# A change to a kernel

A Trainium2 kernel in Tile. Each change is traced through the code before it is run; then its result is given, and at the end why.

## The inputs

From the reference program:

~~~python
D_MODEL = 1024
BATCH = 1
SEQ = 512
DEPTH = 2
HEAD_DIM = 64
MIX_WIDTH = D_MODEL
ATT_Q_HEADS = (MIX_WIDTH // 2) // HEAD_DIM
ATT_KV_HEADS = 2
ATT_GROUP = ATT_Q_HEADS // ATT_KV_HEADS
ATT_WIDTH = ATT_Q_HEADS * HEAD_DIM
ATT_KV_WIDTH = ATT_KV_HEADS * HEAD_DIM
WINDOW = 128
BLOCK = 128
RWKV_HEADS = (MIX_WIDTH // 4) // HEAD_DIM
RWKV_WIDTH = RWKV_HEADS * HEAD_DIM
DECAY_LORA = 64
ICLR_LORA = 64
GATE_LORA = 128
RWKV_GN_EPS = 64e-5
CONV_WIDTH = MIX_WIDTH - ATT_WIDTH - RWKV_WIDTH
CONV_K = 3
ATT_PROJ_WIDTH = ATT_WIDTH + 2 * ATT_KV_WIDTH
RWKV_SIZES = (RWKV_WIDTH, RWKV_WIDTH, RWKV_WIDTH, DECAY_LORA, ICLR_LORA, GATE_LORA)
RWKV_PROJ_WIDTH = 3 * RWKV_WIDTH + DECAY_LORA + ICLR_LORA + GATE_LORA
CONV_PROJ_WIDTH = 3 * CONV_WIDTH
PROJ_WIDTH = ATT_PROJ_WIDTH + RWKV_PROJ_WIDTH + CONV_PROJ_WIDTH
D_FF = 2816
N_MOD = 9
EPS = 1e-6
GRID_W = 64
CTX_LEN = 256
D_MIX = D_MODEL
MLSTM_HEADS = 4
MLSTM_WIDTH = D_MIX // 2
MLSTM_HD = MLSTM_WIDTH // MLSTM_HEADS
def setup_inputs(seed=0):
    out = dict(first_inputs(seed))
    for name, value in second_inputs(seed + 1).items():
        if name != "x":
            out[name + "_2"] = value
    return out
def setup_inputs(seed=0):
    import zlib
    import numpy as np
    out = dict(_drawn_inputs(seed))
    spreads = {}
    factors = {'att_q_gain': 5.88,
     'att_k_gain': 6.168,
     'att_sinks': 10.823,
     'rwkv_w_w2': 8.0,
     'rwkv_a0': 2.925,
     'rwkv_a_w2': 3.176,
     'rwkv_gn_w': 2.806,
     'rwkv_gn_b': 8.0,
     'g_mlstm_norm_2': 12.375,
     'b_dw_2': 8.0,
     'g_conv_ln_2': 12.567,
     'b_conv_ln_2': 33.431,
     'g_post_mix_2': 2.802,
     'g_pre_mlp_2': 2.76,
     'g_post_mlp_2': 2.88}
    for name, (base, spread) in spreads.items():
        noise = np.random.default_rng([zlib.crc32(name.encode()), seed]).standard_normal(out[name].shape)
        drawn = base * np.exp(spread * noise) if base else spread * noise
        out[name] = __import__('jax').numpy.asarray(drawn.astype(out[name].dtype))
    for name, factor in factors.items():
        out[name] = (out[name] * factor).astype(out[name].dtype)
    return out
~~~

## The kernel

This version passes the check below. Parts that the changes do not touch are left out, as marked.

~~~python
import math
from contextlib import ExitStack
import numpy as np
import concourse.bass as bass
import concourse.tile as tile
from concourse import mybir
F32 = mybir.dt.float32
F32R = mybir.dt.float32r
BF16 = mybir.dt.bfloat16
I32 = mybir.dt.int32
AF = mybir.ActivationFunctionType
ALU = mybir.AluOpType
# ... lines 13 to 15 left out
T = 512
# ... lines 17 to 22 left out
GN_EPS = 64e-5
# ... lines 24 to 26 left out
for _l in range(DEPTH):
    _COLW += [(f"g_ffn1{_l}", 8), (f"g_mix{_l}", 8), (f"g_ffn2{_l}", 8), (f"b_ada{_l}", 72),
              (f"qg{_l}", 1), (f"kg{_l}", 1), (f"sink{_l}", 8), (f"mu{_l}", 8), (f"w0{_l}", 2),
              (f"a0{_l}", 2), (f"kk{_l}", 2), (f"ka{_l}", 2), (f"rk{_l}", 2), (f"gnw{_l}", 2),
# ... lines 31 to 52 left out
def _pack(i):
# ... lines 54 to 60 left out
    for l in range(DEPTH):
# ... lines 62 to 69 left out
        for key, name in (("w0", "rwkv_w0"), ("a0", "rwkv_a0"), ("kk", "rwkv_k_k"), ("ka", "rwkv_k_a"),
# ... lines 71 to 140 left out
    same = p[:, None] // 64 == p[None] // 64
# ... lines 142 to 158 left out
class Norm:
    def __init__(self, k, pool, tag, hs, n, gkey, sh, sc):
        self.k, self.pool, self.tag, self.hs, self.n, self.sh = k, pool, tag, hs, n, sh
        self.gs = k.small.tile([128, 8], F32, name="gs", tag="gs")
        k.nc.vector.scalar_tensor_tensor(self.gs, sc, 1.0, k.col(gkey, 0, 8), ALU.add, ALU.mult)
        self.X = None
    def __call__(self, acc, sl):
# ... lines 166 to 171 left out
        for j in range(8):
# ... lines 173 to 175 left out
            if j % 2:
                nc.scalar.activation(t, t, AF.Identity, bias=b, scale=g)
            else:
                nc.vector.tensor_scalar(t, t, g, b, ALU.mult, ALU.add)
            hi, lo = self.X[j]
            nc.scalar.copy(hi[:, sl], t)
            nc.vector.tensor_sub(lo[:, sl], t, hi[:, sl].bitcast(F32))
class Kernel:
# ... lines 184 to 190 left out
        self.wraw = pool("wraw", 2)
        self.whp = pool("whp", 4)
# ... lines 193 to 206 left out
    def col(self, key, j=0, n=1):
        o, w = _OFF[key]
        return self.cols[:, o + j:o + j + n]
# ... lines 210 to 225 left out
    def ada_piece(self, pool, src, b0, key, j0, cbs, names):
        nc = self.nc
        outs = [self.modp.tile([128, 8], F32, name=n, tag=n) for n in names]
        def step(j):
# ... lines 230 to 234 left out
            if j == 7:
                for ot in outs:
                    nc.vector.tensor_add(ot, ot, self.col(key, j0, 8))
# ... lines 238 to 255 left out
        raw = self.wraw.tile([128, 1024], F32, name="raw", tag="raw")
        nc.sync.dma_start(raw[:, :n], src)
        wh = self.whp.tile([128, 1024], F32R, name="wh", tag="wh")
# ... lines 259 to 264 left out
        wh, wl = W
# ... lines 266 to 271 left out
    def sweep(self, panels, segs, consume, head=0, tail=0, done=None):
# ... lines 273 to 280 left out
        groups = [(list(range(head)), segs)] if head else []
        groups += [([p], parts) for p in range(head, np_ - tail)]
        if tail:
            groups.append((list(range(np_ - tail, np_)), segs))
# ... lines 285 to 297 left out
    def split(self, hi, lo, src):
        self.nc.scalar.copy(hi, src)
        self.nc.vector.tensor_sub(lo, src, hi.bitcast(F32))
    def split_new(self, pool, src, tag, n=T, **k):
        hi = pool.tile([128, n], F32R, name=tag + "h", tag=tag, **k)
        lo = pool.tile([128, n], F32R, name=tag + "l", tag=tag, **k)
        self.split(hi, lo, src)
        return hi, lo
# ... lines 306 to 320 left out
    def stat(self, srcs, sel, n, pp):
# ... lines 322 to 324 left out
        pool, tag = pp
# ... lines 326 to 330 left out
    def spread(self, rs, n, w, pp, wp=None):
        nc = self.nc
        pool, tag = pp
        ps = pool.tile([128, 512], F32, name="spr", tag=tag)[:, :n]
        for j in range(n // 128):
            if w == 1:
                lhs = rs[:, j:j + 1].to_broadcast([128, 128])
            else:
                lhs = wp.tile([128, 128], F32, name="wide", tag="wide", bufs=1 if self.own else 2)
                nc.vector.tensor_copy(lhs.rearrange("p (w e) -> p w e", w=w),
                                      rs[:, j * w:(j + 1) * w].unsqueeze(2).to_broadcast([128, w, 128 // w]))
            nc.tensor.matmul(ps[:, j * 128:(j + 1) * 128], lhs, self.ident, start=True, stop=True)
        return ps
    def sq_add(self, acc, src, first):
        nc = self.nc
        if first:
            nc.scalar.activation(acc, src, AF.Square)
        else:
            t = self.tmp.tile([128, T], F32, name="sqt", tag="nt")[:, :src.shape[-1]]
            nc.scalar.activation(t, src, AF.Square)
            nc.vector.tensor_add(acc, acc, t)
    def rms_scale(self, acc, n):
        nc = self.nc
        pp = (self.pmx, "mx")
        st = self.stat([acc], self.meanc, n, pp)
        v = self.scratch("rsv")[:, :n // 128]
        nc.vector.tensor_scalar(v, st[:, :, 0], EPS, None, ALU.add)
        return self.spread(self.rsqrt(v), n, 1, pp)
    def group_rsqrt(self, sq, n, pp, mul, eps):
        st = self.stat([sq], self.c1[:, CI_HS:CI_HS + 2], n, pp)
        v = self.scratch("rsv")[:, :n // 64]
        st = st.rearrange("p j w -> p (j w)")
        if eps is None:
            self.nc.vector.tensor_scalar(v, st, mul, None, ALU.max)
        else:
            self.nc.vector.tensor_scalar(v, st, mul, eps, ALU.mult, ALU.add)
        return self.rsqrt(v)
    def sigmoid(self, dst, src, bias=0.0, scale=-1.0):
        nc = self.nc
        nc.scalar.activation(dst, src, AF.Exp, bias=bias, scale=scale)
        nc.vector.tensor_scalar(dst, dst, 1.0, None, ALU.add)
        nc.vector.reciprocal(dst, dst)
    def ffn(self, l, which, norm, gt, nxt, before=(), ada=()):
# ... lines 374 to 419 left out
    def attention(self, l, ap, Q, kn, v):
        nc = self.nc
        pp = (self.pmy, "my")
        def scales(z):
            sq = self.tmp.tile([128, T], F32, name="asq", tag="nt")
            nc.scalar.activation(sq, z, AF.Square)
            return self.group_rsqrt(sq, T, pp, 1.0 / 64, EPS)
        kg = self.small.tile([128, 1], F32, name="kg", tag="kg")
        nc.vector.tensor_mul(kg, self.col(f"kg{l}"), self.col(f"qg{l}"))
        sp = self.spread(scales(kn), T, 2, pp, ap)
        nc.vector.scalar_tensor_tensor(kn, kn, kg, sp, ALU.mult, ALU.mult)
# ... lines 431 to 437 left out
        for j in range(4):
# ... lines 439 to 443 left out
            for g in range(2):
                rows = slice(64 * g, 64 * g + 64)
                sink = self.col(f"sink{l}", j + 4 * g)
                for tp in range(2):
# ... lines 448 to 453 left out
                        nc.tensor.matmul(ps[:, i, (0 if qt else 128):], q[rows, qt * 128:(qt + 1) * 128],
                                         kn[rows, k0:(qt + 1) * 128], start=True, stop=True)
                    if tp == 0:
                        nc.vector.memset(s[:, 0, 0:128], -BIG)
                        nc.vector.tensor_add(s[:, 0, 128:], ps[:, 0, 128:], mask[:, 128:])
                        nc.vector.tensor_add(s[:, 1], ps[:, 1], mask)
                    else:
                        nc.vector.tensor_add(s, ps, mask.unsqueeze(1).to_broadcast([128, 2, 256]))
                    nc.vector.tensor_reduce(mx, s, AX.X, ALU.max)
                    sc = qs[:, 2 * tp:2 * tp + 2, g]
                    nm = ap.tile([128, 2], F32, name="anm", tag="anm", bufs=3)
                    nc.vector.tensor_mul(nm, mx, sc)
                    nc.vector.tensor_scalar(nm, nm, sink, -1.0, ALU.max, ALU.mult)
                    sm = ap.tile([128, 2, 2], F32, name="asm", tag="asm", bufs=3)
                    for i in range(2):
                        nc.scalar.activation(s[:, i], s[:, i], AF.Exp, bias=nm[:, i:i + 1],
                                             scale=sc[:, i:i + 1], accum_out=sm[:, 0, i:i + 1])
                    nc.scalar.activation(sm[:, 1], nm, AF.Exp, bias=sink)
                    nc.vector.tensor_add(sm[:, 0], sm[:, 0], sm[:, 1])
                    nc.vector.reciprocal(sm[:, 0], sm[:, 0])
                    for i in range(2):
                        nc.vector.tensor_scalar(s[:, i], s[:, i], sm[:, 0, i:i + 1], None, ALU.mult)
                    pt = self.pmy.tile([128, 2, 2, 128], F32, name="pt", tag="my")
                    for i in range(2):
                        for b in range(2):
                            if 2 * tp + i or b:
                                nc.tensor.transpose(pt[:, i, b, :], s[:, i, b * 128:(b + 1) * 128], self.ident)
                    ptt = ap.tile([128, 2, 2, 128], F32, name="ptt", tag="ptt", bufs=2)
                    lo = 0 if tp else 128
                    nc.scalar.copy(flat(ptt)[:, lo:], flat(pt)[:, lo:])
                    for i in range(2):
                        qt = 2 * tp + i
                        bs = [1] if qt == 0 else [0, 1]
                        for n_, b in enumerate(bs):
                            nc.tensor.matmul(po[rows, qt * 128:(qt + 1) * 128], vt[:, qt - 1 + b, rows],
                                             ptt[:, i, b, :], start=n_ == 0, stop=n_ == len(bs) - 1)
            nc.scalar.copy(q, po)
    def rwkv_lora(self, l, rp):
        nc = self.nc
        self.lora = rp.tile([128, 512], F32, name="lora", tag="lora")
        nc.sync.dma_start(self.lora, self.a["lora"][l])
        self.neg = rp.tile([128, 4], F32, name="neg", tag="neg")
        nc.vector.tensor_scalar(self.neg[:, 0:2], self.col(f"w0{l}", 0, 2), -1.0, None, ALU.mult)
        nc.vector.tensor_scalar(self.neg[:, 2:4], self.col(f"a0{l}", 0, 2), -1.0, None, ALU.mult)
        self.chm = rp.tile([128, 256], BF16, name="chm", tag="chm")
        nc.gpsimd.memset(self.chm, 1.0)
        nc.gpsimd.memset(self.chm.rearrange("p (c t) -> p c t", t=64)[:, :, 0:1], 0.0)
        self.idb = rp.tile([128, 64], F32, name="idb", tag="idb")
        for hd in range(2):
            hr = slice(64 * hd, 64 * hd + 64)
            nc.vector.tensor_copy(self.idb[hr], self.ident[hr, hr])
        self.SS = [None, None]
        self.mu1 = rp.tile([128, 8], F32, name="mu1", tag="mu1")
        nc.vector.tensor_scalar(self.mu1, self.col(f"mu{l}", 0, 8), -1.0, 1.0, ALU.mult, ALU.add)
    def shift(self, l, dst, ps, j, sl, last):
        nc = self.nc
        n = sl.stop - sl.start
        mu = self.col(f"mu{l}", j)
        nc.scalar.activation(dst[:, sl], ps, AF.Copy, scale=self.mu1[:, j:j + 1])
        c = sl.start
        nc.vector.scalar_tensor_tensor(dst[:, c + 1:sl.stop], ps[:, 0:n - 1], mu, dst[:, c + 1:sl.stop], ALU.mult, ALU.add)
        if c:
            nc.vector.scalar_tensor_tensor(dst[:, c:c + 1], last, mu, dst[:, c:c + 1], ALU.mult, ALU.add)
        if sl.stop < T:
            nc.scalar.copy(last, ps[:, n - 1:n])
    def rwkv_group(self, l, rp, P, p, hf):
        nc = self.nc
        N = 256
        lora, neg = self.lora, self.neg
        pp = (self.pmx, "mx")
        bd = self.c1[:, CI_BD:CI_BD + 128]
        C4 = lambda z: z.rearrange("p (c t) -> p c t", t=64)
        tl = lambda nm, bufs=2: rp.tile([128, N], F32, name=nm, tag=nm, bufs=bufs)
        ps = lambda nm: self.pmx.tile([128, 512], F32, name=nm, tag="mx")[:, :N]
        pc = slice(p * 128, (p + 1) * 128)
        r, k, v, wa, gd = (P[j][:, N * hf:N * hf + N] for j in (p, 2 + p, 4 + p, 6, 7))
        if p == 0:
            nc.scalar.activation(wa[0:64], wa[0:64], AF.Tanh)
            self.sigmoid(gd, gd)
        RAV = rp.tile([128, 4, 3, 64], F32, name="RAV", tag="RAV", bufs=2)
# ... lines 534 to 556 stand in the diff
        nc.vector.tensor_mul(BKB[:, :, 0, :], C4(kk), C4(ip))
        nc.vector.tensor_scalar(al, al, 1.0, self.col(f"ka{l}", p), ALU.subtract, ALU.mult)
        nc.vector.scalar_tensor_tensor(k, al, 1.0, k, ALU.add, ALU.mult)
# ... lines 560 to 580 stand in the diff
        nc.vector.tensor_mul(yp, yp, r)
        return yp
    def rwkv_chunks(self, rp, p, RAV, BKB, ep, yp):
        nc = self.nc
        cs = range(4)
        idb = self.idb
        hr = [slice(0, 64), slice(64, 128)]
        ot = [slice(64, 128), slice(0, 64)]
        I64 = [self.ident[0:64, 0:64], self.ident[64:128, 64:128]]
        g1m = self.c1[:, CI_G1:CI_G1 + 128].unsqueeze(1).to_broadcast([128, 4, 128])
        G1, BKt, UV = [], [], []
        for hd in range(2):
            pg = self.pmx.tile([128, 4, 128], F32, name="pG1", tag="mx")
            for i, c in enumerate(cs):
                if hd == 0:
                    nc.tensor.matmul(pg[:, i, :], BKB[hr[0], c, :, :], RAV[hr[0], c, 0:2, :], start=True, stop=True)
                else:
                    for z in range(2):
                        nc.tensor.matmul(pg[hr[z], i, :], BKB[hr[1], c, 1 - z, :], RAV[hr[1], c, 0:2, :], start=True, stop=True)
            G = rp.tile([128, 4, 128], F32, name="G1", tag=f"G1{hd}", bufs=2)
            nc.vector.tensor_mul(G, pg, g1m)
            G1.append(G)
            pb = self.pmx.tile([128, 2, 4, 64], F32, name="pbk", tag="mx")
            for i, c in enumerate(cs):
                if hd == 0:
                    nc.tensor.transpose(pb[:, 0, i, :], BKB[hr[0], c, :, :], I64[0])
                    nc.tensor.transpose(pb[:, 1, i, :], RAV[hr[0], c, 1:3, :], I64[0])
                else:
                    for z in range(2):
                        nc.tensor.matmul(pb[hr[z], 0, i, :], BKB[hr[1], c, 1 - z, :], I64[1], start=True, stop=True)
                        nc.tensor.matmul(pb[hr[z], 1, i, :], RAV[hr[1], c, 2 - z, :], I64[1], start=True, stop=True)
            tk = rp.tile([128, 2, 4, 64], F32, name="tk", tag=f"tk{hd}", bufs=2)
# ... lines 613 to 618 stand in the diff
        lvm = lambda n: self.c1[:, CI_LV + 64 * n:CI_LV + 64 * n + 64].unsqueeze(1).to_broadcast([128, 4, 64])
        idb4 = idb.unsqueeze(1).to_broadcast([128, 4, 64])
        TT = rp.tile([128, 4, 64], F32, name="TT", tag="cT", bufs=2)
        Tm = rp.tile([128, 4, 64], F32, name="Tm", tag="cB", bufs=2)
        for n in range(6):
            Lm = rp.tile([128, 4, 64], F32, name="Lm", tag="cC", bufs=2)
            nc.vector.tensor_mul(Lm, LT, lvm(n))
            px = self.pmx.tile([128, 4, 64], F32, name="px", tag="mx")
            for i in range(4):
                for hd in range(2):
                    nc.tensor.matmul(px[hr[hd], i, :], Lm[hr[hd], i, :],
                                     idb[hr[hd], :] if n == 0 else Tm[hr[hd], i, :], start=True, stop=True)
            if n == 0:
# ... lines 632 to 637 stand in the diff
            for i in range(4):
                for hd in range(2):
                    nc.tensor.matmul(pt[hr[hd], 0, i, :], X1[hr[hd], i, :], TT[hr[hd], i, :], start=True, stop=True)
            if n < 5:
                for i in range(4):
                    for hd in range(2):
# ... lines 644 to 655 stand in the diff
                nc.tensor.matmul(px[hr[hd], 0, i, :], TT[hr[hd], i, :], UV[hd][hr[hd], i, :], start=True, stop=True)
                nc.tensor.matmul(px[hr[hd], 1, i, :], TT[hr[hd], i, :], MV[hr[hd], i, :], start=True, stop=True)
        nW = rp.tile([128, 4, 64], F32, name="nW", tag="cD", bufs=2)
# ... lines 659 to 664 stand in the diff
                nc.tensor.matmul(pg[hr[hd], 0, i, :], nW[hr[hd], i, :], BKt[hd][hr[hd], i, :], start=True, stop=True)
                nc.tensor.matmul(pg[hr[hd], 1, i, :], nW[hr[hd], i, :], G1[hd][hr[hd], i, 0:64], start=True, stop=True)
        Gm = rp.tile([128, 4, 64], F32, name="Gm", tag="cB", bufs=2)
# ... lines 668 to 674 stand in the diff
            pS = self.pmx.tile([128, 64], F32, name="pS", tag="mx")
            for hd in range(2):
                some = prev[c] is not None
                if some:
# ... lines 679 to 684 stand in the diff
                some = prev[c] is not None
                if some:
                    nc.tensor.matmul(py[hr[hd], i, :], prev[c][hr[hd], :], Rp[hr[hd], i, :], start=True, stop=False)
                nc.tensor.matmul(py[hr[hd], i, :], UV[hd][:, i, :], G1[hd][:, i, 0:64], start=not some, stop=True)
        nc.scalar.copy(yp.rearrange("p (c t) -> p c t", t=64), py)
    def mix1(self, l, norm, gt, nxt):
        nc, tc, a = self.nc, self.tc, self.a
        wi, wo = a["mixi"][l], a["mixo"][l]
        hg = self.small.tile([128, 8], F32, name="hg", tag="hg")
        nc.vector.tensor_scalar(hg, gt, 1.0, None, ALU.add)
        acc = self.acc()
        X = norm.X
        segs = [("x", X, HA), ("x", X, HB)]
        with ExitStack() as st:
            rp = st.enter_context(tc.tile_pool(name="rp", bufs=1))
            ap = st.enter_context(tc.tile_pool(name="ap", bufs=1))
            self.free("mix1")
            self.rwkv_lora(l, rp)
            P = [rp.tile([128, T], F32, name=f"rin{j}", tag=f"rin{j}") for j in range(8)]
            last = rp.tile([128, 8], F32, name="last", tag="last")
            def take(order):
                def f(p, key, sl, ps):
                    j = order[p]
                    self.shift(l, P[j], ps, j, sl, last[:, j:j + 1])
                return f
            order = [6, 7, 2, 0, 4, 3, 1, 5]
# ... lines 711 to 718 stand in the diff
            def conv(p, key, sl, ps):
                b, k = divmod(p, 3)
                if k == 0:
                    u = us[b] = ap.tile([128, T + 2], F32, name="cu", tag="s", bufs=2)
                    nc.vector.memset(u[:, 0:2], 0.0)
                    nc.scalar.copy(u[:, 2:], ps)
                elif k == 1:
                    u = us[b]
                    nc.vector.tensor_mul(u[:, 2:], u[:, 2:], ps)
                    w = [self.col(f"cw{l}", 3 * b + z) for z in range(3)]
                    ct = ap.tile([128, T], F32, name="ct", tag="ct", bufs=2)
                    nc.vector.tensor_scalar(ct, u[:, 0:T], w[0], None, ALU.mult)
                    nc.vector.scalar_tensor_tensor(ct, u[:, 1:T + 1], w[1], ct, ALU.mult, ALU.add)
                    nc.vector.scalar_tensor_tensor(ct, u[:, 2:T + 2], w[2], ct, ALU.mult, ALU.add)
                    cv.append(ct)
                else:
                    nc.vector.tensor_mul(cv[b], cv[b], ps)
            self.sweep([wi[14 + 2 * k + b] for b in range(2) for k in (1, 2, 0)], full, conv)
            qkv = {}
            def att(p, key, sl, ps):
                j = (4, 5, 0, 1, 2, 3)[p]
                if j == 4:
                    t = ap.tile([128, T], F32, name="kn", tag="kn")
                elif j == 5:
                    t = ap.tile([128, T], F32, name="v", tag="s", bufs=2)
                else:
                    t = ap.tile([128, T], F32, name="q", tag="q", bufs=4)
                nc.scalar.copy(t, ps)
                qkv[j] = t
            self.sweep([wi[j] for j in (4, 5, 0, 1, 2, 3)], full, att)
            self.own = ap
            self.attention(l, ap, [qkv[j] for j in range(4)], qkv[4], qkv[5])
            self.own = None
            Z = [self.split_new(self.xp, y, "x") for y in [qkv[j] for j in range(4)] + cv]
            def out(m, key, sl, ps):
                nc.vector.scalar_tensor_tensor(self.h[m][:, sl], ps, hg[:, m:m + 1], self.h[m][:, sl], ALU.mult, ALU.add)
            self.sweep([wo[m] for m in range(8)], [("x", Z, slice(0, T))], out)
            follow = nxt()
            W = [self.loadw(a["mixr"][l][z]) for z in range(2)]
# ... lines 758 to 764 stand in the diff
                    ps = self.pmm.tile([128, 512], F32, name="mm", tag="mm")[:, :256]
                    self.mm3(ps, W[m // 4], Zh, slice(0, 256), (m % 4) * 256)
                    out(m, "x", sl, ps)
                    self.sq_add(acc[:, sl], self.h[m][:, sl], m == 0)
                follow(acc, sl)
        return follow
    def block1(self):
        nc, a = self.nc, self.a
        with ExitStack() as st:
            self.psum(st, pmm=2, pmx=3, pmy=3)
            one1 = st.enter_context(self.tc.tile_pool(name="one1", bufs=1))
            self.c1 = one1.tile([128, CI_END], F32, name="c1", tag="c1")
            self.mods, self.mods2, self.adab = {}, {}, 3
            M = self.mods
            mk = lambda g, l, i: lambda: Norm(self, self.xp, "x", self.h, T, f"{g}{l}", M[l, i], M[l, i + 1])
            acc0 = self.acc()
            def first():
                n = mk("g_ffn1", 0, 0)()
                for sl in (HA, HB):
                    n(acc0, sl)
                return n
            def start(pool):
                cb = self.cond_rows(pool, 0)
                nc.sync.dma_start(self.cols, a["cols"])
                for i in (1, 0):
                    M[0, i] = self.ada_piece(pool, a["ada"][0], 8 * i, "b_ada0", 8 * i, [cb], [f"mod{i}"])[0]
                self.spare()
                for j in range(8):
                    nc.sync.dma_start(self.h[j], a["x"][j])
                    for sl in (HA, HB):
                        self.sq_add(acc0[:, sl], self.h[j][:, sl], j == 0)
                nc.sync.dma_start(self.c1, a["c1"])
                M[0, 2] = self.ada_piece(pool, a["ada"][0], 16, "b_ada0", 16, [cb], ["mod2"])[0]
            for l in range(DEPTH):
                more = [lambda pool, l=l: self.ada1(pool, [(l, i) for i in (4, 3, 5, 7, 6, 8)])]
                n = self.ffn(l, 1, first if l == 0 else (lambda: follow), lambda: M[l, 2], mk("g_mix", l, 3),
                             before=[start] if l == 0 else (), ada=more)
                n = self.mix1(l, n, M[l, 5], mk("g_ffn2", l, 6))
                if l + 1 < DEPTH:
                    more = [lambda pool, l=l: self.ada1(pool, [(l + 1, i) for i in (1, 0, 2)])]
                    nx = mk("g_ffn1", l + 1, 0)
                else:
                    more = [lambda pool: self.ada2(pool, 0)]
                    nx = self.enter2
                follow = self.ffn(l, 2, lambda n=n: n, lambda: M[l, 8], nx, ada=more)
        return follow
    def psum(self, st, **bufs):
        for k, n in bufs.items():
            setattr(self, k, st.enter_context(self.tc.tile_pool(name=k, bufs=n, space=PSUM)))
    def gates(self, mp, ps, bias, n, m0, gM):
        nc = self.nc
        nt = n // 128
        tl = lambda nm, tag: mp.tile([128, T], F32, name=nm, tag=tag)[:, :n]
        G, A, F = tl("gG", "q512"), tl("gA", "k512"), tl("gF", "V512")
        RT = mp.tile([128, T], F32, name="gR", tag="qE", bufs=2)[:, :n]
        nc.scalar.activation(G, ps, AF.Identity, bias=bias)
        nc.scalar.activation(A, G, AF.Abs)
        nc.scalar.activation(A, A, AF.Exp, scale=-1.0)
        nc.scalar.activation(A, A, AF.Ln, bias=1.0)
        nc.vector.scalar_tensor_tensor(A, G, 0.0, A, ALU.min, ALU.subtract)
        nc.gpsimd.memset(RT, 0.0)
        M = gM[:, :n]
        for r, step in ((0, 1), (64, -1)):
            a, b = slice(r, r + 4), slice(r + 32, r + 36)
            nc.vector.tensor_tensor_scan(F[a, ::step], self.onesP[b, 0:1].to_broadcast([4, n]), A[b, ::step],
                                         0.0, ALU.mult, ALU.add)
            nc.vector.tensor_sub(RT[a], G[a], F[a])
            nc.vector.tensor_tensor_scan(M[a, ::step], RT[a, ::step], RT[a, ::step],
                                         0.0 if m0 is None else m0[a, :], ALU.max, ALU.max)
            nc.vector.scalar_tensor_tensor(RT[b], F[a], -1.0, M[a], ALU.mult, ALU.subtract)
        pt = self.pmx.tile([128, 512], F32, name="gT", tag="mx")[:, :n].rearrange("p (j e) -> p j e", e=128)
        for j in range(nt):
            nc.tensor.transpose(pt[:, j, :], RT[:, j * 128:(j + 1) * 128], self.ident)
        tag = f"gC{nt}"
        gc = mp.tile([128, nt, 4, 4], F32, name=tag, tag=tag)
        for j in range(nt):
            nc.vector.tensor_copy(gc[:, j], pt[:, j, :].rearrange("p (q e) -> p q e", e=32)[:, :, 0:4])
        em = mp.tile([128, nt, 2, 4], F32, name="em", tag=f"em{nt}")
        for j in range(nt):
            nc.scalar.activation(em[:, j], gc[:, j, 1:4:2, :], AF.Exp)
# ... lines 845 to 855 left out
    def conv3(self, dst, ps, w, n):
        nc = self.nc
        nc.scalar.activation(dst, ps, AF.Copy, scale=w[1])
# ... lines 859 to 877 left out
    def mlstm_head(self, mp, hd, q, k, V1, gt, state, sig, gcol, n):
# ... lines 879 to 882 left out
        for d, r in enumerate((0, 64) if n == T else (32, 96)):
# ... lines 884 to 891 left out
            for j in range(nt):
# ... lines 893 to 898 left out
                nc.scalar.activation(di, dm[:, j, :], AF.Exp, bias=bias, scale=-1.0)
                if w > 128:
                    mo = mb[:, (j + 1) * 128:] if d == 0 else mb[:, :j * 128]
                    nc.scalar.activation(oi, mo, AF.Exp, bias=bias, scale=-1.0)
            Es.append(spans)
            if state is not None:
                CT, m0b = state
                x = mp.tile([128, T], F32, name="qE", tag="qE", bufs=2)[:, :n]
                nc.scalar.activation(x, mb, AF.Exp, bias=m0b[:, d, hd:hd + 1], scale=-1.0)
# ... lines 908 to 944 left out
    def conv_module(self, mp, l, us, ys, n):
        nc = self.nc
        for b in range(2):
            w = lambda k: self.col(f"dw{l}", 31 * b + k)
            nc.vector.tensor_scalar(ys[b], us[b][:, 0:n], w(0), self.col(f"bdw{l}", b), ALU.mult, ALU.add)
# ... lines 950 to 954 left out
        sq = []
        for b in range(2):
            nc.vector.scalar_tensor_tensor(ys[b], pm, -1.0 / 256, ys[b], ALU.mult, ALU.add)
            t = self.tmp.tile([128, T], F32, name="csq", tag="nt")[:, :n]
            nc.scalar.activation(t, ys[b], AF.Square)
            sq.append(t)
        st = self.stat(sq, self.onesP[:, 0:2], n, (self.pmx, "mx"))
        v = self.scratch("rsv")[:, :n // 128]
        nc.vector.tensor_scalar(v, st[:, :, 0], 1.0 / 256, EPS, ALU.mult, ALU.add)
        sp = self.spread(self.rsqrt(v), n, 1, (self.pmx, "mx"))
        for b in range(2):
            nc.vector.tensor_mul(ys[b], ys[b], sp)
            nc.vector.tensor_scalar(ys[b], ys[b], self.col(f"gln{l}", b), self.col(f"bln{l}", b), ALU.mult, ALU.add)
# ... lines 968 to 970 left out
    def fourier(self, mp, zs, tab, n):
# ... lines 972 to 974 left out
        GH = []
        for b in range(2):
            hi = mp.tile([128, 4, 256], F32R, name="GHh", tag="GH", bufs=4)
            lo = mp.tile([128, 4, 256], F32R, name="GHl", tag="GH", bufs=4)
            for j in range(nt):
                ps = self.pmx.tile([128, 512], F32, name="pf", tag="mx")[:, 0:256]
                nc.tensor.matmul(ps, zs[b][:, j * 128:(j + 1) * 128], cs, start=True, stop=True)
                nc.scalar.copy(hi[:, j, :], ps)
                nc.vector.tensor_sub(lo[:, j, :], ps, hi[:, j, :].bitcast(F32))
            GH.append((hi, lo))
        py = [self.pmx.tile([128, 512], F32, name="pY", tag="mx")[:, :n] for b in range(2)]
        for j in range(nt):
            th, tlo = self.loadw(tab[j])
            for b in range(2):
                hi, lo = GH[b]
                for z in range(2):
                    g = slice(128 * z, 128 * z + 128)
                    t = slice(n * z, n * z + n)
                    nc.tensor.matmul(py[b], lo[:, j, g], th[:, t], start=j == 0 and z == 0, stop=False)
                    nc.tensor.matmul(py[b], hi[:, j, g], tlo[:, t], start=False, stop=False)
                    nc.tensor.matmul(py[b], hi[:, j, g], th[:, t], start=False, stop=j == nt - 1 and z == 1)
        for b in range(2):
            nc.scalar.copy(zs[b], py[b])
    def mix2(self, l, NX, NC, gx, gc, nxt):
# ... lines 999 to 1007 left out
        with ExitStack() as st:
            mst = st.enter_context(ExitStack())
            mp = mst.enter_context(tc.tile_pool(name="mp", bufs=1))
# ... lines 1011 to 1032 left out
            bg = self.col(f"bg{l}")
# ... lines 1034 to 1049 left out
            nc.vector.tensor_scalar(kc, self.col(f"qkc{l}", 12, 12), 128 ** -0.5, None, ALU.mult)
            for hd in range(4):
# ... lines 1052 to 1067 left out
                def q_in(p, key, sl, ps):
                    n = SZ[key]
                    Q[key] = mp.tile([128, n], F32, name=f"q{n}", tag=f"q{n}")
                    self.conv3(Q[key], ps, [self.col(f"qkc{l}", 3 * hd + z) for z in range(3)], n)
# ... lines 1072 to 1075 left out
                gm = self.col(f"gm{l}", hd)
# ... lines 1077 to 1098 left out
    def post(self, l, what, O, po, gx, gc, follow):
        nc = self.nc
        G, acc = {}, {}
        for key, gate in (("x", gx), ("c", gc)):
            if gate is not None:
                G[key] = self.small.tile([128, 8], F32, name="gg", tag="gg")
                nc.vector.tensor_mul(G[key], gate, self.col(f"g_post_{what}{l}", 0, 8))
# ... lines 1106 to 1122 left out
    def mlp2(self, l, NX, NC, gx, gc, nxt, ada=()):
        nc, tc, a = self.nc, self.tc, self.a
        w1, w2 = a["m1"][l], a["m2"][l]
        with ExitStack() as st:
# ... lines 1127 to 1137 left out
            for pi, kc in enumerate(pieces):
# ... lines 1139 to 1141 left out
                def up(p, key, sl, ps):
# ... lines 1143 to 1145 left out
                    hi, lo = hid[key][p]
                    self.split(hi[:, sl], lo[:, sl], t)
# ... lines 1148 to 1209 left out
def kernel(**inputs):
    import concourse.bacc as _bacc
    import concourse.tile as _tile
    from concourse.bass_utils import run_bass_kernel_spmd as _run
# ... lines 1214 to 1223 left out
~~~

## The check

Each version is built for the chip and then run in the instruction-level simulator with its race detector on. The run must end, and the outputs must be finite and agree with the reference within bounds. A version can fail by a data race, a semaphore race, a deadlock, NaN or inf, wrong values, a read of memory that it has not written, or a refusal by the build. The simulator fills memory that was never written with NaN and refuses most reads of bytes that still belong to an earlier tile. Tile gives a tile its slot at its first write; tiles of one tag take their slots in the order in which the code first writes them, while other ready work may be reordered; a deadlock over slots is found when the kernel is built.

## Change 1, to the kernel above

~~~diff
--- before.py
+++ after.py
@@ -534,23 +534,26 @@
         BKB = rp.tile([128, 4, 2, 64], F32, name="BKB", tag="BKB", bufs=2)
         pz = ps("pz")
         nc.tensor.matmul(pz, lora[0:64, pc], wa[0:64, :], start=True, stop=True)
-        dec = tl("dec")
+        dec = tl("al")
         self.sigmoid(dec, pz, bias=neg[:, p:p + 1])
         cum = tl("cum")
         nc.vector.tensor_tensor_scan(cum, self.chm, dec, 0.0, ALU.mult, ALU.add)
         ep = rp.tile([128, 4, 65], F32, name="ep", tag="ep", bufs=2)
         nc.vector.memset(ep[:, :, 0:1], 1.0)
         nc.scalar.activation(ep[:, :, 1:65], C4(cum), AF.Exp, scale=-EXPH)
-        ip = tl("dec")
+        ip = cum
         nc.scalar.activation(ip, cum, AF.Exp, scale=EXPH)
+        yield
         pa = ps("pa")
         nc.tensor.matmul(pa, lora[64:128, pc], wa[64:128, :], start=True, stop=True)
         al = tl("al")
         self.sigmoid(al, pa, bias=neg[:, 2 + p:3 + p])
-        sq = tl("cum")
-        nc.scalar.activation(sq, k, AF.Square, scale=self.col(f"kk{l}", p))
-        sp = self.spread(self.group_rsqrt(sq, N, pp, 1e-24, None), N, 2, pp, rp)
+        yield
         kk = tl("kk")
+        nc.scalar.activation(kk, k, AF.Square, scale=self.col(f"kk{l}", p))
+        y = self.group_rsqrt(kk, N, pp, 1e-24, None)
+        yield
+        sp = self.spread(y, N, 2, pp, rp)
         nc.vector.scalar_tensor_tensor(kk, k, self.col(f"kk{l}", p), sp, ALU.mult, ALU.mult)
         nc.vector.tensor_mul(RAV[:, :, 1, :], C4(kk), ep[:, :, 0:64])
         nc.vector.tensor_mul(kk, kk, al)
@@ -560,21 +563,27 @@
         nc.vector.tensor_mul(BKB[:, :, 1, :], C4(k), C4(ip))
         nc.vector.tensor_mul(RAV[:, :, 0, :], C4(r), ep[:, :, 1:65])
         nc.scalar.copy(RAV[:, :, 2, :], C4(v))
+        yield
         nc.vector.scalar_tensor_tensor(al, r, self.col(f"rk{l}", p), k, ALU.mult, ALU.mult)
         pb = ps("pb")
         nc.tensor.matmul(pb, bd, al, start=True, stop=True)
         nc.vector.tensor_mul(v, v, pb)
+        yield
         pg = ps("pg")
         nc.tensor.matmul(pg, lora[:, 256 + p * 128:256 + (p + 1) * 128], gd, start=True, stop=True)
         nc.scalar.copy(r, pg)
         yp = tl("yp", 4)
-        self.rwkv_chunks(rp, p, RAV, BKB, ep, yp)
+        yield
+        yield from self.rwkv_chunks(rp, p, RAV, BKB, ep, yp)
+        yield
         pm = ps("pm")
         nc.tensor.matmul(pm, bd, yp, start=True, stop=True)
         nc.vector.scalar_tensor_tensor(yp, pm, -1.0 / 64, yp, ALU.mult, ALU.add)
-        sq = tl("cum")
-        nc.scalar.activation(sq, yp, AF.Square)
-        sp = self.spread(self.group_rsqrt(sq, N, pp, 1.0 / 64, GN_EPS), N, 2, pp, rp)
+        yield
+        nc.scalar.activation(k, yp, AF.Square)
+        y = self.group_rsqrt(k, N, pp, 1.0 / 64, GN_EPS)
+        yield
+        sp = self.spread(y, N, 2, pp, rp)
         nc.vector.tensor_mul(yp, yp, sp)
         nc.vector.tensor_scalar(yp, yp, self.col(f"gnw{l}", p), self.col(f"gnb{l}", p), ALU.mult, ALU.add)
         nc.vector.tensor_add(yp, yp, v)
@@ -613,6 +622,7 @@
             nc.scalar.copy(tk, pb)
             BKt.append(tk[:, 0])
             UV.append(tk[:, 1])
+            yield
         LT = rp.tile([128, 4, 64], F32, name="LT", tag="cA", bufs=2)
         for hd in range(2):
             nc.vector.tensor_copy(LT[hr[hd]], G1[hd][hr[hd], :, 64:128])
@@ -632,6 +642,7 @@
                 nc.vector.tensor_sub(TT, idb4, Lm)
                 nc.vector.tensor_sub(Tm, idb4, px)
                 continue
+            yield
             X1 = rp.tile([128, 4, 64], F32, name="X1", tag="cD", bufs=2)
             nc.scalar.copy(X1, px)
             pt = self.pmx.tile([128, 2, 4, 64], F32, name="pt2", tag="mx")
@@ -644,12 +655,14 @@
                         nc.tensor.matmul(pt[hr[hd], 1, i, :], TT[hr[hd], i, :], X1[hr[hd], i, :], start=True, stop=True)
                 nc.vector.tensor_sub(Tm, Tm, pt[:, 1])
             nc.vector.tensor_sub(TT, TT, pt[:, 0])
+            yield
         pmv = self.pmx.tile([128, 4, 64], F32, name="pmv", tag="mx")
         for i in range(4):
             for hd in range(2):
                 nc.tensor.matmul(pmv[hr[hd], i, :], G1[hd][ot[hd], i, 64:128], UV[hd][ot[hd], i, :], start=True, stop=True)
         MV = rp.tile([128, 4, 64], F32, name="MV", tag="cC", bufs=2)
         nc.scalar.copy(MV, pmv)
+        yield
         px = self.pmx.tile([128, 2, 4, 64], F32, name="pX", tag="mx")
         for i in range(4):
             for hd in range(2):
@@ -659,6 +672,7 @@
         nc.vector.tensor_scalar(nW, px[:, 0], -1.0, None, ALU.mult)
         for hd in range(2):
             nc.scalar.mul(UV[hd][hr[hd]], px[hr[hd], 1], -1.0)
+        yield
         pg = self.pmx.tile([128, 2, 4, 64], F32, name="pGR", tag="mx")
         for i in range(4):
             for hd in range(2):
@@ -668,7 +682,8 @@
         nc.vector.tensor_add(Gm, pg[:, 0], idb4)
         Rp = rp.tile([128, 4, 64], F32, name="Rp", tag="cA", bufs=2)
         nc.vector.tensor_add(Rp, pg[:, 1], RAV[:, :, 0, :])
-        SS = rp.tile([128, 4, 64], F32, name="SS", tag="SS", bufs=3)
+        yield
+        SS = rp.tile([128, 4, 64], F32, name="SS", tag="SS", bufs=4)
         prev = [self.SS[p]] + [SS[:, c, :] for c in range(3)]
         self.SS[p] = SS[:, 3, :]
         for i, c in enumerate(cs):
@@ -679,6 +694,7 @@
                     nc.tensor.matmul(pS[hr[hd], :], Gm[hr[hd], i, :], prev[c][hr[hd], :], start=True, stop=False)
                 nc.tensor.matmul(pS[hr[hd], :], BKt[hd][:, i, :], UV[hd][:, i, :], start=not some, stop=True)
             nc.vector.tensor_scalar(SS[:, c, :], pS, ep[:, c, 64:65], None, ALU.mult)
+            yield
         py = self.pmx.tile([128, 4, 64], F32, name="py", tag="mx")
         for i, c in enumerate(cs):
             for hd in range(2):
@@ -711,8 +727,14 @@
             self.sweep([wi[6 + j] for j in order], segs, take(order), head=GRP)
             Zr = {}
             for hf in range(2):
-                for p in range(2):
-                    Zr[hf, p] = self.rwkv_group(l, rp, P, p, hf)
+                live = {p: self.rwkv_group(l, rp, P, p, hf) for p in range(2)}
+                while live:
+                    for p in list(live):
+                        try:
+                            next(live[p])
+                        except StopIteration as e:
+                            Zr[hf, p] = e.value
+                            del live[p]
             cv = []
             us = {}
             full = [("x", X, slice(0, T))]
@@ -758,7 +780,8 @@
             for hf, sl in ((0, HA), (1, HB)):
                 Zh = []
                 for p in range(2):
-                    hi, lo = (rp.tile([128, 256], F32R, name="zr", tag=t, bufs=2) for t in (("dec", "cum"), ("al", "kk"))[p])
+                    hi, lo = (rp.tile([128, w], F32R, name="zr", tag=t, bufs=2)[:, 0:256]
+                              for t, w in ((("RAV", 768), ("cum", 256)), (("al", 256), ("kk", 256)))[p])
                     self.split(hi, lo, Zr[hf, p])
                     Zh.append((hi, lo))
                 for m in range(8):
~~~

### Trace

**Step 1. Hunks in order.**
- Hunk 1: `dec` moves to tag "al". `ip` becomes `cum` itself. `sq` (tag "cum") becomes `kk`. Yields appear, one between `group_rsqrt` and `spread`.
- Hunk 2: yields. `rwkv_chunks` becomes a generator reached by `yield from`. The second square goes into `k`, a slice of `P[2+p]`.
- Hunks 3 to 8: yields in `rwkv_chunks`, and tag "SS" goes from 3 to 4 slots.
- Hunk 9: the two groups p = 0, 1 of one `hf` run round-robin.
- Hunk 10: the "zr" hi tile for p = 0 moves from "dec" to "RAV", width 768, sliced to 256.

**Step 2. Tag "al", two slots.** The order of first writes is dec(p0), dec(p1), al(p0), al(p1). The last reader of dec(p0) is `tensor_tensor_scan(cum, self.chm, dec, ...)`, issued before the first yield, so al(p0) waits only for that scan. dec(p1) is freed likewise by its own scan. al(p0) then lives until `nc.tensor.matmul(pb, bd, al, ...)`. Nothing else asks for the tag until `hf` = 1, when both have finished. Two live tiles fit two slots.

**Step 3. Tag "cum" and the in-place Exp.** Is cum read after `nc.scalar.activation(ip, cum, AF.Exp, scale=EXPH)` destroys it? Its other reader is the `ep` activation with scale -EXPH, one line earlier on the same engine and tracked by Tile. After that only `ip` is wanted, by the two `BKB` multiplies. The old `sq = tl("cum")` requests are gone, so cum(p0) and cum(p1) are the only live tiles.

**Step 4. `kk` as square buffer.** Square(k·kk_col) is written to `kk` and `stat` reads it. Then `scalar_tensor_tensor(kk, k, ..., sp, ...)` overwrites it from `k` and `sp`, not from old `kk`. The later write follows the stat read as a write-after-read on the tile. The values equal the old ones.

**Step 5. `k` as square buffer.** Are any reads of `k` left? They are `BKB[:, :, 1, :]` and the `al` product with rk, both before `rwkv_chunks`. The slice is `P[2+p][:, 256*hf:256*hf+256]`: p0 writes P[2], p1 writes P[3], and `hf` = 1 reads the other half. So nobody wants the overwritten bytes. `r` is overwritten by `nc.scalar.copy(r, pg)` after both of its readers, and `v` is multiplied after the copy to RAV.

**Step 6. Shared `wa` and `gd`.** For p = 0 the Tanh and sigmoid are in place on rows that p = 1 also reads. The dict iterates 0 first, so `next(live[0])` emits both before `next(live[1])` emits its `pz` matmul. No later line writes them for this `hf`.

**Step 7. `y` across a yield.** p0 yields holding `y`, then p1 calls `group_rsqrt`, which asks for `self.scratch("rsv")` again, then p0 spreads. The bodies of `scratch` and `rsqrt` are left out.
- If each call makes a pool tile, even one slot suffices. p1's write waits for p0's `tensor_copy` into the wide tiles. Those copies need only `y` and two "wide" slots (`self.own` is None here, so bufs = 2, and n = 256 gives two trips). They do not depend on p1, so no cycle forms, since ready work may move ahead.
- If scratch were one fixed buffer, p0's `y` would be overwritten. No printed line shows that, so it stays a residual doubt.

**Step 8. PSUM tag "mx", three slots.** Which tile crosses a yield? `pz`, `pa`, `pb`, `pg`, `pm`, stat and spread outputs are all consumed in their own segment. Only `px` for n = 1..5 crosses: written, yield, then `nc.scalar.copy(X1, px)`.
- First trip: p0 emits n = 0 (px consumed by `tensor_sub(Tm, idb4, px)`), then n = 1 px, yield. p1 does the same. Live: px0, px1.
- Next p0 copies X1, frees px0 and writes pt2 in the third slot. Then p1 copies, frees px1, and takes a free slot.
- n = 3 repeats this. n = 5 has px0, px1, pt2(p0), pt2(p1), then `pmv`.
The peak is three, and each awaited release depends on work that needs no later slot.

**Step 9. Chunk tags, two slots each.** Both generators have the same number of yields, so they stay in step.
- cA: LT0, LT1, Rp0, Rp1. LT's last read is the n = 5 `tensor_mul(Lm, LT, ...)`, before Rp.
- cT: TT0, TT1 only.
- cB: Tm0, Tm1, Gm0, Gm1. Tm's last read is the n = 5 px matmul.
- cC: p0 writes Lm for n = 0 and n = 1 in one segment, then p1 does the same. Each dies at its px matmuls (and at `tensor_sub(TT, idb4, Lm)`). MV0, MV1 close the list, each read in the next segment.
- cD: X1 tiles die in their segment. nW0 and nW1 cross one yield together, filling exactly two.
- `G1{hd}`, `tk{hd}`, RAV, BKB, ep: one per group, two groups alive. yp has 4 slots for 4 groups.

**Step 10. "SS".** hf = 0 makes SS(p0) and SS(p1); both last columns are kept in `self.SS`. hf = 1 makes two more while `prev[0]` still reads the old ones. Four live, four slots. At hf = 0 `prev[0]` is None, guarded by `some`. Each chunk writes `SS[:, c, :]` before the next pS reads it as `prev[c+1]`, across a yield but in that generator's own order.

**Step 11. PSUM accumulation.** In `pS`, hd = 0 writes partitions 0-63 and hd = 1 writes 64-127. The Trainium skill's PSUM page puts clearing per bank and quadrant, so these do not clear each other. Each start/stop pair sits inside one segment, and the groups use different tiles, hence different banks. In `py` the same holds per half, and each column's start/stop pair is complete before the next column's start.

**Step 12. Hunk 10.** RAV is 4·3·64 = 768 elements, 3072 bytes, equal to the new tile. Only columns 0:256 are written, by `split`, and only those are read, through `slice(0, 256)`. `hi.bitcast(F32)` on a slice has a printed precedent in `Norm`: `hi[:, sl].bitcast(F32)`. The inside of `mm3` is left out. RAV's last reader, the Rp add, precedes in both groups. Zr tiles are yp, a different tag. `(…)[p]` evaluates with the loop's p.

**Step 13. Space and Python.** "dec" removes 2·1024 bytes and SS adds 1024, so the total shrinks by 1024. `return yp` reaches `e.value`. The `list(live)` copy permits deletion.

**Step 14. Weighing.** No fault was found. The riskiest new access is p0's `spread(y, ...)` after p1's `group_rsqrt`. The printed lines close it only on the footing that scratch tiles come from a pool. Among printed accesses the riskiest is hf = 1's read of `self.SS[p]` while both new SS tiles are live, closed by `bufs=4`. The forecast is a pass.

Verdict before the run: it passes the check (chance of passing: 88 in 100).

### Result

The version passed the check.

## Why change 1 passed

A near version deadlocked:

~~~text
DeadlockException: Deadlock detected!
Tile SS_5147 (needed by I-5153, InstTensorScalarPtr from kernel.py::696) is waiting for a slot of tag 'SS' (without tag= or offset=, a tile's tag is its name) of pool 'rp' (bufs=3); all of that tag's slots are held by SS_4328, SS_4333, SS_5140.
Tile wh_6922 (needed by I-6924, InstTensorCopy from kernel.py::260) is waiting for a slot of tag 'wh' (without tag= or offset=, a tile's tag is its name) of pool 'whp' (bufs=4); all of that tag's slots are held by wh_6536, wh_6542, wh_6910, wh_6916.
[cut]
~~~

From that version to this one:

~~~diff
--- before.py
+++ after.py
@@ -535,5 +535,5 @@
         pz = ps("pz")
         nc.tensor.matmul(pz, lora[0:64, pc], wa[0:64, :], start=True, stop=True)
-        dec = tl("dec")
+        dec = tl("al")
         self.sigmoid(dec, pz, bias=neg[:, p:p + 1])
         cum = tl("cum")
@@ -684,5 +684,5 @@
         nc.vector.tensor_add(Rp, pg[:, 1], RAV[:, :, 0, :])
         yield
-        SS = rp.tile([128, 4, 64], F32, name="SS", tag="SS", bufs=3)
+        SS = rp.tile([128, 4, 64], F32, name="SS", tag="SS", bufs=4)
         prev = [self.SS[p]] + [SS[:, c, :] for c in range(3)]
         self.SS[p] = SS[:, 3, :]
@@ -781,5 +781,6 @@
                 Zh = []
                 for p in range(2):
-                    hi, lo = (rp.tile([128, 256], F32R, name="zr", tag=t, bufs=2) for t in (("dec", "cum"), ("al", "kk"))[p])
+                    hi, lo = (rp.tile([128, w], F32R, name="zr", tag=t, bufs=2)[:, 0:256]
+                              for t, w in ((("RAV", 768), ("cum", 256)), (("al", 256), ("kk", 256)))[p])
                     self.split(hi, lo, Zr[hf, p])
                     Zh.append((hi, lo))
~~~

The likeliest place to break was `SS`. Both halves of both groups ask for that tag. In the second half each group still reads its old tile as `prev[0]`, in the first `pS` matmul and again in the `py` matmul.

The near version had `bufs=3` and deadlocked: SS_4328 and SS_4333 (likely the first half's tiles) and SS_5140 (likely p = 0's new one) hold all slots, and SS_5147 waits at a `tensor_scalar` write, likely p = 1's first `SS[:, c, :]`.

The likely cycle: SS_4328 is released only after p = 0's `py` matmul. Round-robin emission puts `py` behind p = 1's second `pS` in tag "mx". That `pS` first writes by reading p = 1's `SS[:, 0, :]`, which has no slot. The wait on `wh` is likely a consequence.

The rule, from the check's text, is that tiles of one tag are first written in code order. `bufs=4` equals the four tiles, so none waits. The other edits, "al" for "dec" and the zr tile in "RAV", pay for or follow from space. In the original kernel p = 0 finished, `py` included, before p = 1 asked, so three sufficed.

On a chip. No chip run of this version is shown, and a pass in the simulator leaves that open.

The trace in hindsight. Step 10 decided it: two old and two new `SS` tiles, four live, four slots. It counted demand but did not follow what three slots would do, namely the `py` and `pS` order in tag "mx"; the near run shows that this count was the real risk. Step 7 rests on the left-out bodies of `scratch` and `rsqrt`; the pass settles in the simulator that `y` survives the interleaving. Step 12 rests on the left-out `mm3`, settled the same way. The recount agrees: "dec" frees 2048 bytes per partition, `SS` takes 1024 more, and the zr tile of 768 elements is 3072 bytes, as RAV is.

To carry over. When sequential groups become round-robin generators, count for each tag the tiles whose last reader now comes after the other group's first write, state carried from the previous pass included. With too few slots, follow that last reader through the order of its PSUM tag.
